# A change to a kernel

A Trainium2 kernel in raw Bass. Each change is traced through the code before it is run; then its result is given, and at the end why.

## The inputs

From the reference program:

~~~python
D_MODEL = 1024
BATCH = 1
SEQ = 256
DEPTH = 2
DEC_BATCH = 1
DEC_SEQ = 512
PAST_LEN = 128
GRID_W = 64
N_MIXERS = 2
N_RET_LAYERS = (DEPTH + 1) // 2
N_NA_LAYERS = DEPTH // 2
RET_HEADS = 4
RET_QK_DIM = D_MODEL // RET_HEADS
RET_V_DIM = 2 * D_MODEL // RET_HEADS
RET_CHUNK = 128
ROPE_THETA = 10000.0
NA_HEADS = 16
NA_HEAD_DIM = D_MODEL // NA_HEADS
NA_MAX_ROWS = 8
NA_WIN_COLS = 16
NA_Q_COLS = 16
NA_BAND_COLS = 32
N_EXPERTS = 16
EC_CAPACITY = 2
D_FF_EXPERT = D_MODEL
PLE_DIM = 256
NORM_EPS = 1e-6
kernel_name = "hybrid_retention_natten_ec_encoder"
F32 = jnp.float32
_drawn_inputs = setup_inputs
def setup_inputs(seed: int = 0) -> dict:
    key = jax.random.key(seed)
    ks = jax.random.split(key, 24)
    def nrm(k, shape, scale):
        return jax.random.normal(k, shape, F32) * scale
    def gain(k, shape):
        return 1.0 + 0.05 * jax.random.normal(k, shape, F32)
    D = D_MODEL
    base_logit = jnp.asarray(np.log(2.0 ** (5 + np.arange(RET_HEADS)) - 1.0), F32)
    return {
        "x_prompt": nrm(ks[0], (BATCH, SEQ, D), 1.0),
        "x_sample": nrm(ks[1], (DEC_BATCH, DEC_SEQ, D), 1.0),
        "p_prompt": nrm(ks[2], (DEPTH, BATCH, SEQ, PLE_DIM), 1.0),
        "p_sample": nrm(ks[3], (DEPTH, DEC_BATCH, DEC_SEQ, PLE_DIM), 1.0),
        "ret_w_in": nrm(ks[4], (N_RET_LAYERS, D, 6 * D), D ** -0.5),
        "ret_decay_logit": base_logit[None, None, :] + nrm(ks[5], (N_RET_LAYERS, 2, RET_HEADS), 0.1),
        "ret_gn_w": gain(ks[6], (N_RET_LAYERS, 2 * D)),
        "ret_w_out": nrm(ks[7], (N_RET_LAYERS, 2 * D, D), (2 * D) ** -0.5),
        "na_w_in": nrm(ks[8], (N_NA_LAYERS, D, 3 * D), D ** -0.5),
        "na_rpb": nrm(ks[9], (N_NA_LAYERS, NA_HEADS, 2 * NA_MAX_ROWS - 1, 2 * NA_WIN_COLS - 1), 0.1),
        "na_w_out": nrm(ks[10], (N_NA_LAYERS, D, D), D ** -0.5),
        "mix_norm": gain(ks[11], (DEPTH, D)),
        "ffn_norm": gain(ks[12], (DEPTH, D)),
        "ple_norm": gain(ks[13], (DEPTH, D)),
        "router_w": nrm(ks[14], (DEPTH, D, N_EXPERTS), D ** -0.5),
        "exp_w_gate": nrm(ks[15], (DEPTH, N_EXPERTS, D, D_FF_EXPERT), D ** -0.5),
        "exp_w_up": nrm(ks[16], (DEPTH, N_EXPERTS, D, D_FF_EXPERT), D ** -0.5),
        "exp_w_down": nrm(ks[17], (DEPTH, N_EXPERTS, D_FF_EXPERT, D), D_FF_EXPERT ** -0.5),
        "ple_w_up": nrm(ks[18], (DEPTH, PLE_DIM, D), PLE_DIM ** -0.5),
        "ple_w_gate": nrm(ks[19], (DEPTH, D, D), D ** -0.5),
        "final_norm": gain(ks[20], (D,)),
    }
def setup_inputs(seed=0):
    import zlib
    import numpy as np
    out = dict(_drawn_inputs(seed))
    spreads = {}
    factors = {'na_rpb': 3.38, 'ple_norm': 3.877}
    for name, (base, spread) in spreads.items():
        noise = np.random.default_rng([zlib.crc32(name.encode()), seed]).standard_normal(out[name].shape)
        drawn = base * np.exp(spread * noise) if base else spread * noise
        out[name] = __import__('jax').numpy.asarray(drawn.astype(out[name].dtype))
    for name, factor in factors.items():
        out[name] = (out[name] * factor).astype(out[name].dtype)
    return out
~~~

## The kernel

This version passes the check below. Parts that the changes do not touch are left out, as marked.

~~~python
from contextlib import ExitStack
import numpy as np
import concourse.bass as bass
from concourse import mybir
ALU = mybir.AluOpType
ACT = mybir.ActivationFunctionType
AX_X = mybir.AxisListType.X
F32 = mybir.dt.float32
F32R = mybir.dt.float32r
BF16 = mybir.dt.bfloat16
U32 = mybir.dt.uint32
P = 128
D = 1024
DT = D // P
SEQ_P, SEQ_S = 256, 512
TOK = SEQ_P + SEQ_S
TT = TOK // P
GROUPS = [(0, SEQ_P), (SEQ_P, SEQ_S)]
HALF = 512
EPS = 1e-6
# ... lines 21 to 26 stand in the diff
GRID_W = 64
NA_HEADS, NA_DH = 16, 64
QUAD = 4
QUADS = NA_HEADS // QUAD
ROWS_P, ROWS_S = SEQ_P // GRID_W, SEQ_S // GRID_W
COLS_P, COLS_S = P // ROWS_P, P // ROWS_S
# ... lines 33 to 35 left out
WIDE_S, WIDE_P = 3 * COLS_S, 3 * COLS_P
A_P = 2 * ROWS_P - 1
A0_P = RPB_A // 2 - (ROWS_P - 1)
EXPERTS = 16
# ... lines 40 to 50 left out
class Plan:
# ... lines 52 to 54 left out
    def add(self, phase, keys, passes=1):
# ... lines 56 to 64 left out
        place, first, per = self.where[phase, key]
# ... lines 66 to 68 left out
        self.eng, self.sem, self.base, self.local, self.i, self.per = eng, sem, 0, 0, 0, 0
# ... lines 70 to 111 left out
OUT_TILES = (2, 3, 4, 5, 0, 1)
# ... lines 113 to 145 left out
    for c, (steps, before) in enumerate(NA_SPLITS):
# ... lines 147 to 158 left out
    before = NA_DENSE.get(u - 1)
    ready = before[0] if before and before[1][-1] == 1 and (more or before[0][0][0] != "n") else None
    return part(u), part(u - 2), part(u - 4) if u % 2 == 0 else None, part(u - 4), dense, ready
def na_keys(more):
# ... lines 163 to 180 left out
        banks = place.get(kind, [6, 7])
        out.append((k, banks[n % len(banks)]))
# ... lines 183 to 189 stand in the diff
        def sb(name, shape, dt=F32):
            return ctx.enter_context(nc.sbuf_tensor(name, shape, dt))
        def sem(name):
            return ctx.enter_context(nc.semaphore(name))
# ... lines 194 to 196 left out
        bias_p = nc.dram_tensor("bias_p", [COLS_P, NA_HEADS, A_P, WIDE_P], F32, kind="Internal").ap()
# ... lines 198 to 200 left out
        def put(name, shape, at_kb, dt=F32):
            return nc.alloc_sbuf_tensor_at(name, shape, dt, offset=arena + int(at_kb * KB))
# ... lines 203 to 205 left out
        xt = [put(f"xt{k}", [P, DT, TOK], 96 + 24 * k, F32R) for k in range(2)]
        w_parts = [put(f"w_parts{k}", [P, 2, 2048], kb, F32R) for k, kb in enumerate((96, 112, 128, 160))]
        resid = put("resid", [P, TT, D], 144)
# ... lines 209 to 227 left out
        rw = put("rw", [P, 2, DT, EXPERTS], 95)
# ... lines 229 to 235 left out
        m_y = put("m_y", [CAP, D], 156)
# ... lines 237 to 243 stand in the diff
        e_pt = [put(f"e_pt{k}", [P, 2, TOK], 32 + 6 * k, F32R) for k in range(2)]
# ... lines 245 to 247 left out
        n_qk = [put(f"n_qk{k}", [P, 4, TOK], kb, F32R) for k, kb in enumerate((48, 188))]
# ... lines 249 to 254 left out
        n_w = [put(f"n_w{f}", [P, 2, 2048], kb, F32R) for f, kb in enumerate((48, 176))]
# ... lines 256 to 262 stand in the diff
        minus_half = sb("minus_half", [P, 8])
        lg = sb("lg", [P, 2 * RET_HEADS])
        stats = sb("stats", [P, TT, 6])
        mv = sb("mv", [P, TT, 2])
        mvr = sb("mvr", [P, TT])
# ... lines 268 to 279 left out
        bank = [ctx.enter_context(nc.psum_tensor(f"bank{b}", [P, HALF], F32)) for b in range(8)]
# ... lines 281 to 353 left out
        raw_full = [sem(f"raw_full{b}") for b in range(2)]
# ... lines 355 to 361 stand in the diff
        held = sem("held")
        x_in = [sem(f"x_in{g}") for g in range(2)]
        decay_in, first_gain_in = sem("decay_in"), sem("first_gain_in")
        const_in, bias_table, gn_in, ident_set = sem("const_in"), sem("bias_table"), sem("gn_in"), sem("ident_set")
        late_in = sem("late_in")
        gain_in = [sem(f"gain_in{b}") for b in range(2)]
        norm_sq = [sem(f"norm_sq{n}") for n in range(7)]
        norm_rs = [sem(f"norm_rs{n}") for n in range(7)]
        norm_rows = [sem(f"norm_rows{n}") for n in range(7)]
# ... lines 371 to 379 left out
        moe_exp = [sem(f"moe_exp{l}") for l in range(2)]
        moe_aff = [sem(f"moe_aff{l}") for l in range(2)]
        moe_top = [sem(f"moe_top{l}") for l in range(2)]
        moe_rows = [sem(f"moe_rows{l}") for l in range(2)]
# ... lines 384 to 399 left out
        def fill(pe, phase, key, i=0):
            b, first, per, _ = psum.get(phase, key, i)
            if first > 1 or per:
                pe.wait_ge(bank_free[b], at(first - 1, per, i))
            return bank[b], bank_full[b]
        def filled(eng, phase, key, i=0):
# ... lines 406 to 408 left out
        def matmuls_done(eng, phase, key, i=0):
            b, _, _, n = psum.get(phase, key, i)
            eng.wait_ge(bank_full[b], n)
        def drained(eng, phase, key, i=0):
            b, _, _, n = psum.get(phase, key, i)
            eng.wait_ge(bank_free[b], n)
        def split_done(eng, l, phase, c, i=0):
            eng.wait_ge(moe_wl[l], chunk_count(phase, c, i))
        def parts_used(eng, l, phase, c, i=0):
# ... lines 418 to 431 left out
        def raw_free(eng, phase, c, i=0):
            _, _, _, n = splits_n.get(phase, (c, pieces_of(phase) - 1), i)
            eng.wait_ge(part_l, n)
        def part_free(eng, phase, end_phase, c, i=0, kind=None, before=0):
# ... lines 436 to 445 left out
        def high_of_chunk(act, phase, c, i=0, dst=None, pieces=None):
            n_dmas = chunks[phase.rstrip("01") if phase[0] in "pr" else phase][c][0]
            b, first, per, _ = raw_loads.get(phase, (c, n_dmas - 1), 0)
            for k in pieces or range(pieces_of(phase)):
                if k == 0:
                    act.wait_ge(raw_full[b], at(16 * first, 16 * per, i))
                cols = piece(phase, k)
                nc.scalar.copy((d_parts[:, b, 0, :] if dst is None else dst)[:, cols], raw[:, b, cols]).then_inc(part_h, 1)
        def low_of_chunk(dve, phase, c, i=0, dst=None, pieces=None):
            b = buffer_of(phase, c)
            high, low = (d_parts[:, b, 0, :], d_parts[:, b, 1, :]) if dst is None else dst
            for k in pieces or range(pieces_of(phase)):
                cols = piece(phase, k)
# ... lines 459 to 473 left out
        def tile_rows(src, t, order):
            if not order:
                return [(src[t * P:(t + 1) * P, :], resid[:, t, :])]
            rows, cols, first, k = (ROWS_P, COLS_P, 0, t) if t < 2 else (ROWS_S, COLS_S, SEQ_P, t - 2)
            at_row = lambda r: first + r * GRID_W + k * cols
            return [(src[at_row(r):at_row(r) + cols, :], resid[r * cols:(r + 1) * cols, t, :]) for r in range(rows)]
        def normed(n, t):
            if n in (0, 1, 4):
                return {0: xn_first, 1: xn_mid, 4: xn_late}[n][t][:, :]
            return e_us[:, t, :] if n in (3, 6) else xn[:, t % 2, :]
        def nth(n, t):
# ... lines 485 to 490 stand in the diff
            return ("ret", "naout")[l] if g == 1 else f"route{l}"
# ... lines 492 to 495 left out
        def rows_stored(eng, l):
            eng.wait_ge(resid_saved[l], 16 * (TT if l else 2))
            eng.wait_ge(rows_out[l], 16 * 2)
            eng.wait_ge(sample_out[l], 16 * 4)
        block = ctx.enter_context(nc.Block())
        @block.sync
        def _(sp):
# ... lines 503 to 508 left out
            def chunk(phase, c, *srcs):
                b = buffer_of(phase, c)
                nt, n = srcs[0].shape[1], srcs[0].shape[2]
                dst = raw[:, b, 0:nt * n * len(srcs)].rearrange("p (t f) -> p t f", t=nt)
# ... lines 513 to 534 left out
            for c in range(len(RET_CHUNKS)):
                if c >= 16:
                    bias_rows(c - 16)
                if c == 2:
                    sp.dma_start(cos_t[:], rope_cos).then_inc(const_in, 16)
                    sp.dma_start(sin_t[:], rope_sin).then_inc(const_in, 16)
                    sp.dma_start(r_diff[:, :], row_minus_col).then_inc(const_in, 16)
                if c == 3:
                    sp.dma_start(resid[:, 2:TT, :], x_sample[0].rearrange("(t p) d -> p t d", p=P)).then_inc(x_in[1], 16)
                if c == 8:
# ... lines 545 to 550 stand in the diff
            def moe_loads(l, *before):
                def load(c, n, place=None):
                    place = c if place is None else place
                    w = (exp_w_gate, exp_w_up, exp_w_down)[c // 4]
                    dst = wt[:, place // 2, place % 2 * 2048:place % 2 * 2048 + 2048].rearrange("p (t f) -> p t f", t=2)
                    sp.dma_start(dst, block_of(w[l, n], 2 * (c % 4), 2, 0, D)).then_inc(slot_full[place], 16)
                if l == 0:
                    raw_free(sp, "ret", len(RET_CHUNKS) - 1)
                else:
                    raw_free(sp, "naout", 3)
                for c in range(12):
                    if c == 2:
# ... lines 563 to 568 stand in the diff
                for c in range(8):
# ... lines 570 to 633 left out
            for t in range(TT):
                sp.wait_ge(norm_rows[6], t + 1)
                sp.dma_start(outs[t], normed(6, t)).then_inc(final_out, 16)
            sp.wait_ge(final_out, 16 * TT)
        @block.gpsimd
        def _(pool):
            chain = Chain(pool, pool_step)
            gains = [mix_norm[0], ffn_norm[0], ple_norm[0], mix_norm[1], ffn_norm[1], ple_norm[1], final_norm]
            def load_gain(n):
                pool.dma_start(gain[:, n % 2, :], gains[n].rearrange("(a d) -> a d", a=1).broadcast_to([P, D]))\
                    .then_inc(gain_in[n % 2], 16)
            for m in (ident, ident16):
# ... lines 646 to 651 stand in the diff
                return nc.gpsimd.tensor_tensor(dst, meansq[:, t:t + 1], minus_half[:, 0:1], ALU.pow)
            def root(n, t):
                pool.wait_ge(norm_sq[n], nth(n, t))
                rsqrt(sumsq[:, t:t + 1], 1.0 / D, rstd[:, t:t + 1], t).then_inc(norm_rs[n], 1)
# ... lines 656 to 663 left out
            def stored_group(l, g):
                first, n = GROUPS[g]
                a, z = GROUP_TILES[g][0], GROUP_TILES[g][-1] + 1
                done, m = (sample_out if g else rows_out)[l], 1 + 3 * l
                if l:
                    rows, cols = ((ROWS_P, COLS_P), (ROWS_S, COLS_S))[g]
                    by_tile = lambda x: x[first:first + n, :].rearrange("(r t c) d -> t r c d", r=rows, c=cols)
                    pool.wait_ge(norm_sq[m], nth(m, z - 1))
                    for t in GROUP_TILES[g]:
                        pool.dma_start(by_tile(rows_summed[l])[t - a], resid[:, t, :]).then_inc(resid_saved[l], 16)
                else:
                    by_tile = lambda x: x[first:first + n, :].rearrange("(t p) d -> t p d", p=P)
                    pool.wait_ge(norm_sq[m], nth(m, z - 1))
                    pool.dma_start(rows_summed[l][first:first + n, :].rearrange("(t p) d -> p t d", p=P),
                                   resid[:, a:z, :]).then_inc(resid_saved[l], 16)
                for t in GROUP_TILES[g]:
                    pool.wait_ge(norm_rows[m], nth(m, t))
                    pool.dma_start(by_tile(rows_normed[l])[t - a], normed(m, t)).then_inc(done, 16)
            def mixture(l, order):
                rows_stored(pool, l)
                drained(pool, f"route{l}", "idx")
                def gather(e):
                    if isinstance(e, int):
                        rows = idx_t[:, e:e + 1]
                    else:
                        chain.link(nc.gpsimd.tensor_copy(idx_in[:], idx_t[:, bass.ds(e, 1)]))
                        hold(pool)
                        rows = idx_in[:, :]
# ... lines 692 to 725 left out
                rows = natural_rows if l else column_rows
# ... lines 727 to 730 left out
            def load_bias(q, g):
                rows, cols, table, w, lo = ((ROWS_P, COLS_P, bias_p, WIDE_P, 8 * WIDE_S),
                                            (ROWS_S, COLS_S, bias_s, WIDE_S, 0))[g]
                for r in range(rows):
                    a = rows - 1 - r
                    src = table[:, bass.ds(q * QUAD, QUAD), a:a + rows, :].rearrange("c h a w -> c h (a w)")
                    pool.dma_start(bias[r * cols:(r + 1) * cols, :, lo:lo + rows * w], src).then_inc(na_bias[g], 16)
            for t in range(TT):
                root(0, t)
            pool.dma_start(r_gn[:, :], ret_gn_w.broadcast_to([P, 2 * D])).then_inc(gn_in, 16)
            load_gain(1)
            for u in range(len(UNITS)):
# ... lines 743 to 749 stand in the diff
                    k = unit(u)[2] // P + t
# ... lines 751 to 756 stand in the diff
            pool.wait_ge(bias_table, 16 * (COLS_S + COLS_P))
# ... lines 758 to 760 left out
            with pool.Fori(0, QUADS - 1) as q:
                for g, last_unit in enumerate((2 * QUAD - 1, TT * QUAD - 1)):
                    drained(pool, "na", ("s", last_unit), q)
# ... lines 764 to 773 left out
        def _(act):
            def resid_wait(n, t):
# ... lines 776 to 782 stand in the diff
                elif n in (3, 6):
                    act.wait_ge(ple_add[n // 3 - 1], 2 * t + 2)
                else:
                    drained(act, "naout", ("out", t, 1))
# ... lines 787 to 797 left out
            def norm_high(n, t):
                high_columns(n, t, norm_phase(n, t), f"n{n}")
            act.wait_ge(decay_abs, 1)
            nc.scalar.activation(lgt[:, 2, :], lgt[:, 1, :], ACT.Exp, scale=-1.0).then_inc(decay_exp, 1)
# ... lines 802 to 806 left out
            def strip_exp(u):
                act.wait_ge(strip_arg, UNITS[u][0] + 1)
# ... lines 809 to 819 stand in the diff
                    act.wait_ge(ret_rot, 2 * u + j + 1)
                    nc.scalar.copy(r_qk[:, 2 * j:2 * j + 2, 0:n], r_qk_full[g][j][:, :, :])\
                        .then_inc(ret_qk_high, 1)
            def scores_high(u):
                n, nt = unit(u)[3:]
                for t in range(nt):
                    drained(act, "ret", ("s", u, t))
                    nc.scalar.copy(r_s[0][:, t, 0:n], r_s_full[:, t, 0:n]).then_inc(ret_s_high, 1)
# ... lines 828 to 833 left out
            for u in range(len(UNITS)):
                nt = unit(u)[4]
                def transposed(t):
# ... lines 837 to 843 stand in the diff
                    split_ret("v0", 0)
# ... lines 845 to 874 stand in the diff
                    b, done = filled(act, "ret", ("g", u, t))
# ... lines 876 to 983 left out
            def embedding(l):
# ... lines 985 to 1007 left out
                for t in range(TT):
# ... lines 1009 to 1019 left out
                    if l == 0 and t:
# ... lines 1021 to 1029 stand in the diff
            embedding(0)
            def product_out(phase, key, q, i=0):
                kind, k = key
                a, w = (0, SEQ_P) if kind[0] == "n" else (SEQ_P, SEQ_S)
                if kind[-1] == "k":
# ... lines 1035 to 1037 left out
                    else:
                        nc.scalar.copy(n_qk[0][:, k, a:a + w], b[:, 0:w]).then_inc(na_high, 1)
                elif kind[-1] == "v" and k % 2 == 0:
                    b, done = filled(act, phase, key, i)
                    nc.scalar.copy(n_v[:, k, :], b[:, 0:256]).then_inc(done, 1)
# ... lines 1043 to 1053 left out
            def attention(phase, q, i):
                n = len(na_units())
                for u in range(NA_STEPS):
# ... lines 1057 to 1063 left out
                    if score:
# ... lines 1065 to 1069 left out
                        nc.scalar.activation(n_p[:, u % 2, 0:w], n_s[:, u % 2, 0:w], ACT.Exp, bias=nmx[:, u % 2:u % 2 + 1],
                                             scale=-1.0,
# ... lines 1072 to 1089 left out
            for c in range(2, 4):
                high_of_chunk(act, "naout", c, dst=n_w[c - 2][:, 0, :])
            for t in OUT_TILES[2:]:
# ... lines 1093 to 1106 stand in the diff
            embedding(1)
        @block.tensor
        def _(pe):
            def transposes(phase, key, srcs, i=0, w=P):
                b, full = fill(pe, phase, key, i)
# ... lines 1112 to 1114 left out
                last.then_inc(full, 1)
            def keep_busy(phase, key, n):
                b, _ = fill(pe, phase, key)
                for _ in range(n):
# ... lines 1119 to 1128 stand in the diff
                        drained(pe, norm_phase(n, t), norm_key(n, t, c))
# ... lines 1130 to 1143 stand in the diff
                b, full = fill(pe, route_phase(l, g), ("aff", g))
                for k, t in enumerate(GROUP_TILES[g]):
                    last = nc.tensor.transpose(b[0:EXPERTS, k * P:(k + 1) * P], m_lg[l][:, t, :], ident[:, :])
                last.then_inc(full, 1)
            def part_products(parts, x, phase, keys, tiles, weights_stay, first, last, i=0, done=None, m=P):
                for n, key in enumerate(keys):
                    if first:
                        b, full = fill(pe, phase, key, i)
                    else:
                        b, full = bank[psum.get(phase, key, i)[0]], bank_full[psum.get(phase, key, i)[0]]
                    for j in range(tiles):
                        for wk, xk in ((0, 0), (1, 0), (0, 1)):
                            w = parts[wk][:, j, :]
                            y = x(xk, n, j)
                            lhs, rhs = (parts[wk][:, j, weights_stay(n)], y) if weights_stay else (y, w)
                            ins = nc.tensor.matmul(b[0:m, 0:rhs.shape[-1]], lhs, rhs,
                                                   start=(first and j == 0 and wk == xk == 0),
                                                   stop=(last and j == tiles - 1 and xk == 1))
                    if last:
                        ins.then_inc(full, 1)
                if not last and done is not None:
                    ins.then_inc(done, 1)
# ... lines 1166 to 1182 left out
            keep_busy("ret", ("qk", 0, 0), 18)
            columns_ready(0, (0, 1))
            queries_keys(0)
            for u in range(len(UNITS)):
# ... lines 1187 to 1206 stand in the diff
                    drained(pe, "ret", ("v", u, t))
                pe.wait_ge(ret_s_low, tiles_before(u) + nt)
# ... lines 1209 to 1215 stand in the diff
                    transposes("ret", ("tr", u, t), [r_og[t][:, k * P:(k + 1) * P] for k in range(4)])
                parts = chunk_parts("ret", ret_chunk_at("g1", u))
# ... lines 1218 to 1224 stand in the diff
                if u == 0:
                    columns_ready(0, GROUP_TILES[1])
# ... lines 1227 to 1230 left out
                for f in range(2):
                    parts = chunk_parts("ret", ret_chunk_at(f"o{f}", u))
                    for t in range(nt):
                        if f == 0:
                            drained(pe, "ret", ("tr", u, t))
# ... lines 1236 to 1241 stand in the diff
                keep_busy(f"route{l}", "gate", 36)
                pe.wait_ge(moe_top[l], 1)
                for key, src in (("gate", top_v), ("idx", top_f)):
                    b, full = fill(pe, f"route{l}", key)
                    nc.tensor.transpose(b[0:CAP, 0:EXPERTS], src[:, :], ident[0:EXPERTS, 0:EXPERTS]).then_inc(full, 1)
                def rows(phase, e, n):
                    pe.wait_ge(moe_rows[l], at(16, 16, n))
# ... lines 1249 to 1318 left out
            def embedding(l):
# ... lines 1320 to 1335 left out
                for t in range(TT):
                    for c in range(2):
                        drained(pe, phase, ("T2", t, c))
# ... lines 1339 to 1349 left out
            def embedding_inputs(l):
                pe.wait_ge(p_in[l], 16 * (2 if l else ROWS_P + ROWS_S))
# ... lines 1352 to 1358 stand in the diff
            units = na_units()
# ... lines 1360 to 1387 left out
            def attention(phase, q, i):
                for u in range(NA_STEPS):
# ... lines 1390 to 1397 left out
                    if score and score[1] % 2 == 0:
# ... lines 1399 to 1401 left out
                        for qk, kk in ((0, 0), (1, 0), (0, 1)):
                            for k, (b, full) in enumerate(both):
                                rows = slice(k * NA_DH, (k + 1) * NA_DH)
# ... lines 1405 to 1453 left out
                    {"lg": logits, "lt": logit_tiles, "aff": affinities}[k[:-1]](1, 1)
# ... lines 1455 to 1457 left out
        def _(dve):
            chain = Chain(dve, dve_step)
            v = nc.vector
            def scaled(n, t):
                if nth(n, t) == 1 and n == 0:
                    dve.wait_ge(first_gain_in, 16)
                elif nth(n, t) == 1:
                    dve.wait_ge(gain_in[n % 2], 16 * ((n + 1) // 2))
                dve.wait_ge(norm_rs[n], nth(n, t))
                v.scalar_tensor_tensor(out=normed(n, t), in0=resid[:, t, :], scalar=rstd[:, t:t + 1],
                                       in1=gain[:, n % 2, :], op0=ALU.mult, op1=ALU.mult)\
                    .then_inc(norm_rows[n], 1)
# ... lines 1470 to 1476 left out
            def norm_low(n, t):
                low_columns(n, t, norm_phase(n, t), f"n{n}")
# ... lines 1479 to 1566 left out
            def added(u, t, f):
                b, done = filled(dve, "ret", ("out", u, t, f))
                r = resid[:, unit(u)[2] // P + t, f * HALF:(f + 1) * HALF]
                v.tensor_tensor(r, r, b[:, :], ALU.add).then_inc(done, 1)
# ... lines 1571 to 1575 left out
            def shifted_logits(l, g):
                x, smax, _, _ = of_group(l, g)
                b, done = filled(dve, route_phase(l, g), ("lt", g))
                raw_x = b[:, 0:EXPERTS * x.shape[1]].rearrange("p (t e) -> p t e", e=EXPERTS)
                chain.link(v.tensor_reduce(smax, raw_x, AX_X, ALU.max))
                v.tensor_tensor(x, raw_x, wide(smax), ALU.subtract).then_inc(done, 1)
                drained(dve, route_phase(l, g), ("lt", g))
# ... lines 1583 to 1589 stand in the diff
            def by_expert(l, g):
                b, done = filled(dve, route_phase(l, g), ("aff", g))
# ... lines 1592 to 1608 stand in the diff
                    chain.link(v.match_replace(out=a, in_to_replace=top_v[:, c:c + 8], in_values=a, imm_value=-1.0))
            def sample_rows():
                s = slice(0, CAP_S)
                chain.link(v.tensor_copy(top_f[:, s], top_i[:, s]))
                chain.link(v.tensor_scalar(top_f[:, s], top_f[:, s], float(SEQ_P), None, ALU.add))
            def gates_and_rows(l):
                s = slice(CAP_S, CAP)
                v.tensor_copy(top_f[:, s], top_i[:, s]).then_inc(moe_top[l], 1)
                for key, dst in (("gate", gate_t), ("idx", idx_t)):
                    b, done = filled(dve, f"route{l}", key)
                    v.tensor_copy(dst[:, :], b[0:CAP, 0:EXPERTS]).then_inc(done, 1)
# ... lines 1620 to 1631 left out
            for u in range(LAST):
                nt = unit(u)[4]
                low_ret("v1", u)
                if u == 0:
                    queries_low(0)
# ... lines 1637 to 1647 stand in the diff
                    for t in (2, 3):
                        norm_low(0, t)
# ... lines 1650 to 1673 left out
                queries_low(u + 1)
# ... lines 1675 to 1687 stand in the diff
            for t in (4, 5):
                norm_low(1, t)
# ... lines 1690 to 1698 left out
            eight_best(0, 1, 0)
            gated(LAST, 1)
            transposed(LAST, 0)
            eight_best(0, 1, 1)
# ... lines 1703 to 1724 stand in the diff
            gates_and_rows(0)
            def mixture(l, order):
                def low(phase, key, i, parts, c, count):
# ... lines 1728 to 1730 left out
                    v.tensor_tensor(parts[1][:, k, 0:CAP], b[:, 0:4 * CAP].rearrange("p (f n) -> p f n", f=4),
                                    parts[0][:, k, 0:CAP].bitcast(F32), ALU.subtract).then_inc(done, 1)
                def splits(phase, i, *cs):
                    for c in cs:
                        dve.wait_ge(moe_wh[l], chunk_count(phase, c, i))
                        k = LAST_DOWN[c] if phase == "down" else c % 12
                        v.tensor_tensor(w_parts[c % RING][:, 1, :], wt[:, k // 2, k % 2 * 2048:k % 2 * 2048 + 2048],
                                        w_parts[c % RING][:, 0, :].bitcast(F32), ALU.subtract).then_inc(moe_wl[l], 1)
# ... lines 1739 to 1911 left out
            def closed(t, f):
                b, done = filled(dve, "naout", ("out", t, f))
                r = resid[:, t, f * HALF:(f + 1) * HALF]
                v.tensor_tensor(r, r, b[:, :], ALU.add).then_inc(done, 1)
            for t in (2, 3):
                closed(t, 0)
# ... lines 1918 to 1953 stand in the diff
                eight_best(1, 0, k)
# ... lines 1955 to 1979 left out
def kernel(**inputs):
# ... lines 1981 to 1983 left out
    arrays, args = {}, []
# ... lines 1985 to 1990 stand in the diff
    for name, rows in (("y_prompt", SEQ_P), ("y_sample", SEQ_S)):
        args.append(nc.dram_tensor(name, (1, rows, D), F32, kind="ExternalOutput").ap())
# ... lines 1993 to 1995 left out
~~~

## The check

Each version is built for the chip and then run in the instruction-level simulator with its race detector on. The run must end, and the outputs must be finite and agree with the reference within bounds. A version can fail by a data race, a semaphore race, a deadlock, NaN or inf, wrong values, a read of memory that it has not written, or a refusal by the build. The simulator fills memory that was never written with NaN and refuses most reads of bytes that still belong to an earlier tile. The race detector takes semaphore waits and drains, with what follows from them, as order. Queue order serves between TensorE's matmuls and transposes, except in the row-tile case below; on another engine it does not order a compute instruction's write after an earlier compute instruction's read, whatever the distance. It also counts as data races, when nothing orders them, two engines on one PSUM bank and 32-partition quadrant, reads included; two matmuls from different row tiles of one tiling mode into one bank and quadrant; and two Pool instructions in which different Q7 cores both read or both write the same 16 partitions, the cores being counted from each operand's start partition. A wait on an engine's compute instruction covers its earlier compute instructions. Most reads of SBUF or PSUM bytes last written under another tensor's name are refused, padding included.

## Change 1, to the kernel above

~~~diff
--- before.py
+++ after.py
@@ -21,6 +21,7 @@
 RET_HEADS, RET_DK, RET_DV = 4, 256, 512
 UNITS = [(0, 0), (0, 1), (1, 0), (1, 1), (2, 0), (2, 1), (3, 1), (3, 0)]
 LAST = len(UNITS) - 1
+ROUTED = LAST
 GROUP_TILES = [(0, 1), (2, 3, 4, 5)]
 STRIP = SEQ_S + SEQ_S - P
 STRIP0 = SEQ_S - P
@@ -183,7 +184,7 @@
     return out
 def build(nc, x_prompt, x_sample, p_prompt, p_sample, ret_w_in, ret_decay_logit, ret_gn_w, ret_w_out,
           na_w_in, na_rpb_padded, na_w_out, mix_norm, ffn_norm, ple_norm, router_w, exp_w_gate, exp_w_up,
-          exp_w_down, ple_w_up, ple_w_gate, final_norm, rope_cos, rope_sin, row_minus_col, col_mask,
+          exp_w_down, ple_w_up, ple_w_gate, final_norm, rope_cos, rope_sin, row_minus_col, col_mask, ffn_columns,
           y_prompt, y_sample):
     ctx = ExitStack()
     with ctx:
@@ -237,7 +238,7 @@
         m_y2 = put("m_y2", [CAP, D], 148)
         m_xt = [put(f"m_xt{k}", [P, DT, P], 176 + 4 * k, F32R) for k in range(2)]
         m_hidt = [put(f"m_hidt{k}", [P, DT, P], 184 + 4 * k, F32R) for k in range(2)]
-        m_at = [[put(f"m_at{l}{g}", [EXPERTS, GROUPS[g][1]], kb + 2 - 2 * g) for g in range(2)]
+        m_at = [[put(f"m_at{l}{g}", [2 * EXPERTS, GROUPS[g][1]], kb + 2 - 2 * g) for g in range(2)]
                 for l, kb in enumerate((188, 196))]
         m_lg = [put(f"m_lg{l}", [P, TT, EXPERTS], kb) for l, kb in enumerate((191, 199))]
         e_w = [put(f"e_w{c}", [P, 2, 2048], kb, F32R) for c, kb in enumerate((16, 74, 176, 16, 32))]
@@ -256,7 +257,9 @@
         ident = sb("ident", [P, P])
         ident16 = sb("ident16", [P, P], BF16)
         mask = sb("mask", [P, MASK_W], BF16)
-        rw_parts = [sb(f"rw_parts{k}", [P, 2, DT, EXPERTS], F32R) for k in range(2)]
+        rw_parts = sb("rw_parts", [P, 2, DT, 2 * EXPERTS], F32R)
+        rw_gain = sb("rw_gain", [P, 2, DT])
+        two = sb("two", [2 * EXPERTS, EXPERTS])
         sumsq = sb("sumsq", [P, 8])
         meansq = sb("meansq", [P, 8])
         rstd = sb("rstd", [P, 8])
@@ -355,7 +358,7 @@
         part_h, part_l = sem("part_h"), sem("part_l")
         part_used = sem("part_used")
         norm_hi = [sem(f"norm_hi{n}") for n in range(6)]
-        rw_h, rw_l = sem("rw_h"), sem("rw_l")
+        rw_scaled, rw_h, rw_l = sem("rw_scaled"), sem("rw_h"), sem("rw_l")
         ret_th, ple_th, na_th = sem("ret_th"), [sem(f"ple_th{l}") for l in range(2)], sem("na_th")
         na_tl = sem("na_tl")
         dve_step, pool_step = sem("dve_step"), sem("pool_step")
@@ -485,6 +488,12 @@
             return (t + 4) % TT + 1 if n in (1, 4) else t + 1
         def norm_phase(n, t):
             return "naout" if n == 4 else "route0" if n == 1 and t < 2 else "ret"
+        def added_up(eng, n, t):
+            for f in range(2):
+                if n == 1:
+                    drained(eng, "ret", ("out", LAST, t, f) if t < 2 else ("out", LAST - 1, t - 2, f))
+                else:
+                    drained(eng, "naout", ("out", t, f))
         def norm_key(n, t, c):
             return f"n{n}", t, c
         def route_phase(l, g):
@@ -545,6 +554,7 @@
                     sp.dma_start(mask[:], col_mask.bitcast(BF16)).then_inc(late_in, 16)
                     sp.dma_start(rw[:, :, :, :].rearrange("p l t e -> p (l t) e"),
                                  router_w.rearrange("l (t p) e -> p (l t) e", p=P)).then_inc(late_in, 16)
+                    sp.dma_start(rw_gain[:].rearrange("p l t -> p (l t)"), ffn_columns).then_inc(late_in, 16)
                 if c >= 2:
                     raw_free(sp, "ret", c - 2)
                 chunk("ret", c, *ret_chunk(c))
@@ -563,6 +573,7 @@
                         matmuls_done(sp, *before)
                     if c == 6:
                         sp.wait_ge(sample_out[l], 16 * 4)
+                        sp.wait_ge(moe_rows[l], 16)
                     if c == 10:
                         sp.wait_ge(moe_rows[l], 16)
                     load(c, 0)
@@ -646,6 +657,9 @@
                 chain.link(nc.gpsimd.memset(m[:], 0.0))
                 nc.gpsimd.affine_select(out=m[:], in_=m[:], compare_op=ALU.not_equal, fill=1.0, base=0,
                                         pattern=[[-1, P]], channel_multiplier=1).then_inc(ident_set, 1)
+            pool.wait_ge(ident_set, 1)
+            nc.gpsimd.tensor_tensor(two[:, :], ident[0:2 * EXPERTS, 0:EXPERTS], ident[0:2 * EXPERTS, EXPERTS:2 * EXPERTS],
+                                    ALU.add).then_inc(ident_set, 1)
             chain.link(nc.gpsimd.memset(minus_half[:], -0.5))
             def rsqrt(src, scale, dst, t):
                 chain.link(nc.gpsimd.tensor_scalar(meansq[:, t:t + 1], src, scale, EPS, ALU.mult, ALU.add))
@@ -743,7 +757,6 @@
                 if u == LAST:
                     for t in GROUP_TILES[1]:
                         root(1, t)
-                    stored_group(0, 1)
                 for t in range(unit(u)[4]):
                     n = tiles_before(u) + t
                     pool.wait_ge(ret_var, n + 1)
@@ -751,6 +764,7 @@
                     rsqrt(mv[:, k, 1:2], 1.0, mvr[:, k:k + 1], k).then_inc(ret_rstd, 1)
             for t in GROUP_TILES[0]:
                 root(1, t)
+            stored_group(0, 1)
             stored_group(0, 0)
             mixture(0, 0)
             embedding(0)
@@ -776,7 +790,7 @@
                 if n == 0:
                     act.wait_ge(x_in[0 if t < 2 else 1], 16)
                 elif n == 1:
-                    drained(act, "ret", ("out", LAST - (t >= 2), t - 2 * (t >= 2), 1))
+                    added_up(act, 1, t)
                 elif n in (2, 5):
                     first = ROWS_P if t < 2 else ROWS_S
                     act.wait_ge(resid_in[t], 16 * (first + n // 3))
@@ -809,11 +823,14 @@
                 nc.scalar.activation(r_strip[:, :], r_strip[:, :], ACT.Exp).then_inc(strip_set, 1)
             def logit_rows(l, g):
                 b, done = filled(act, route_phase(l, g), ("lg", g))
-                nc.scalar.copy(m_at[l][g][:, :], b[0:EXPERTS, 0:GROUPS[g][1]]).then_inc(done, 1)
+                nc.scalar.copy(m_at[l][g][:, :], b[0:2 * EXPERTS, 0:GROUPS[g][1]]).then_inc(done, 1)
             def exponents(l, g):
+                n = 1 + 3 * l
                 act.wait_ge(moe_sub[l], 2 - g)
-                x = m_lg[l][:, GROUP_TILES[g][0]:GROUP_TILES[g][-1] + 1, :]
-                nc.scalar.activation(x, x, ACT.Exp).then_inc(moe_exp[l], 1)
+                act.wait_ge(norm_rs[n], nth(n, GROUP_TILES[g][-1]))
+                for t in GROUP_TILES[g]:
+                    nc.scalar.activation(m_lg[l][:, t, :], m_lg[l][:, t, :], ACT.Exp, scale=rstd[:, t:t + 1])\
+                        .then_inc(moe_exp[l], 1)
             def queries_high(u):
                 g, n = unit(u)[1], unit(u)[3]
                 for j in range(2):
@@ -837,7 +854,7 @@
                     b, _ = filled(act, "ret", ("tr", u, t))
                     nc.scalar.copy(r_ot[0][:, :, t * P:(t + 1) * P],
                                    b[:, :].rearrange("p (f n) -> p f n", f=4)).then_inc(ret_th, 1)
-                if u == LAST:
+                if u == ROUTED:
                     squares(1, 2)
                     squares(1, 3)
                 if u == 0:
@@ -845,30 +862,32 @@
                     strip_exp(0)
                     squares(0, 2)
                     squares(0, 3)
-                if u == 1:
-                    act.wait_ge(late_in, 2 * 16)
-                    nc.scalar.copy(rw_parts[0][:], rw[:]).then_inc(rw_h, 1)
+                if u == 2:
+                    act.wait_ge(rw_scaled, 1)
+                    nc.scalar.copy(rw_parts[:, :, :, 0:EXPERTS].rearrange("p l t e -> p (l t) e"),
+                                   rw[:].rearrange("p l t e -> p (l t) e")).then_inc(rw_h, 1)
                 split_ret("v1", u)
                 if u == 0:
                     queries_high(0)
                     squares(0, 4)
                     squares(0, 5)
-                if u == LAST:
+                if u == ROUTED:
                     squares(1, 4)
                     squares(1, 5)
                 split_ret("g0", u)
                 for t in range(nt):
                     b, _ = filled(act, "ret", ("v", u, t))
                     nc.scalar.copy(r_v[0][:, t, :], b[:, :]).then_inc(ret_v_high, 1)
-                if u in (0, LAST):
+                if u in (0, ROUTED):
                     for t in GROUP_TILES[1]:
-                        norm_high(int(u == LAST), t)
+                        norm_high(int(u == ROUTED), t)
                 scores_high(u)
                 split_ret("g1", u)
                 if u < LAST:
                     split_ret("qk0", u + 1)
                 else:
                     split_ret("o0", u)
+                if u == ROUTED:
                     logit_rows(0, 1)
                     exponents(0, 1)
                 for t in range(nt):
@@ -1021,9 +1040,9 @@
                         high_columns(n + 1, t - 1, phase, "T3")
                     squares(n + 1, t)
             for t in range(2):
+                norm_high(1, t)
+            for t in range(2):
                 squares(1, t)
-            for t in range(2):
-                norm_high(1, t)
             logit_rows(0, 0)
             exponents(0, 0)
             mixture(0, 0)
@@ -1093,14 +1112,14 @@
                 attended(t)
             act.wait_ge(na_tl, TT)
             for t in OUT_TILES[0:4]:
+                norm_high(4, t)
                 squares(4, t)
-                norm_high(4, t)
             logit_rows(1, 1)
             exponents(1, 1)
             for t in OUT_TILES[4:]:
+                norm_high(4, t)
+            for t in OUT_TILES[4:]:
                 squares(4, t)
-            for t in OUT_TILES[4:]:
-                norm_high(4, t)
             logit_rows(1, 0)
             exponents(1, 0)
             mixture(1, 1)
@@ -1119,10 +1138,14 @@
                     nc.tensor.transpose(b[:, 0:P], ident[:, :], ident[:, :])
             def norm_columns(n, tiles):
                 for t in tiles:
-                    pe.wait_ge(norm_rows[n], nth(n, t))
+                    if n == 0:
+                        pe.wait_ge(norm_rows[n], nth(n, t))
+                    else:
+                        added_up(pe, n, t)
+                    rows = normed(n, t) if n == 0 else resid[:, t, :]
                     for c in range(2):
                         transposes(norm_phase(n, t), norm_key(n, t, c),
-                                   [normed(n, t)[:, (4 * c + k) * P:(4 * c + k + 1) * P] for k in range(4)])
+                                   [rows[:, (4 * c + k) * P:(4 * c + k + 1) * P] for k in range(4)])
             def columns_ready(n, tiles):
                 for t in tiles:
                     for c in range(2):
@@ -1130,14 +1153,19 @@
             def logits(l, g):
                 columns_ready(1 + 3 * l, GROUP_TILES[g])
                 first, n = GROUPS[g]
-                part_products([rw_parts[k][:, l, :, :] for k in range(2)], lambda k, m, j: xt[k][:, j, first:first + n],
-                              route_phase(l, g), [("lg", g)], DT, lambda m: slice(0, EXPERTS), True, True, m=EXPERTS)
+                b, full = fill(pe, route_phase(l, g), ("lg", g))
+                for j in range(DT):
+                    for k in range(2):
+                        last = nc.tensor.matmul(b[0:2 * EXPERTS, 0:n], rw_parts[:, l, j, :], xt[k][:, j, first:first + n],
+                                                start=(j == k == 0), stop=(j == DT - 1 and k == 1))
+                last.then_inc(full, 1)
             def logit_tiles(l, g):
                 drained(pe, route_phase(l, g), ("lg", g))
+                pe.wait_ge(ident_set, 3)
                 b, full = fill(pe, route_phase(l, g), ("lt", g))
                 for k in range(len(GROUP_TILES[g])):
-                    last = nc.tensor.transpose(b[:, k * EXPERTS:(k + 1) * EXPERTS], m_at[l][g][:, k * P:(k + 1) * P],
-                                               ident[0:EXPERTS, 0:EXPERTS])
+                    last = nc.tensor.matmul(b[:, k * EXPERTS:(k + 1) * EXPERTS], m_at[l][g][:, k * P:(k + 1) * P],
+                                            two[:, :], start=True, stop=True)
                 last.then_inc(full, 1)
             def affinities(l, g):
                 pe.wait_ge(moe_aff[l], 2 - g)
@@ -1187,20 +1215,20 @@
                 h, g, first, n, nt = unit(u)
                 columns = lambda k, t, j: xt[k][:, j, first + t * P:first + (t + 1) * P]
                 two_chunks("v", u, [("v", u, t) for t in range(nt)], columns)
-                if u in (0, LAST):
-                    norm_columns(int(u == LAST), (2, 3))
+                if u in (0, ROUTED):
+                    norm_columns(int(u == ROUTED), (2, 3))
                 pe.wait_ge(ret_qk_low, 2 * u + 2)
                 queries = [r_qk[:, 0:2, 0:n], r_qk_low[g][0]]
                 keys = [r_qk[:, 2:4, 0:n], r_qk_low[g][1]]
                 for t in range(nt):
                     part_products([x[:, :, t * P:(t + 1) * P] for x in keys], lambda k, a, j: queries[k][:, j, :], "ret",
                                   [("s", u, t)], 2, lambda a: slice(0, P), True, True)
-                if u in (0, LAST):
-                    norm_columns(int(u == LAST), (4, 5))
+                if u in (0, ROUTED):
+                    norm_columns(int(u == ROUTED), (4, 5))
                 gates = [("g", u, t) for t in range(nt)]
                 part_products(chunk_parts("ret", ret_chunk_at("g0", u)), columns, "ret", gates, 4, None, True, False, 0,
                               part_used)
-                if u == LAST:
+                if u == ROUTED:
                     pe.wait_ge(rw_l, 1)
                     logits(0, 1)
                 for t in range(nt):
@@ -1209,7 +1237,7 @@
                 for t in range(nt):
                     part_products(r_v, lambda k, a, j: r_s[k][:, j, t * P:(t + 1) * P], "ret", [("o", u, t)], nt, None,
                                   True, True)
-                    if u == LAST and t == 0:
+                    if u == ROUTED and t == 0:
                         logit_tiles(0, 1)
                 def gated(t):
                     pe.wait_ge(ret_og, tiles_before(u) + t + 1)
@@ -1218,7 +1246,7 @@
                 for t in range(nt):
                     part_products(parts, lambda k, n, j: xt[k][:, 4 + j, first + t * P:first + (t + 1) * P],
                                   "ret", gates[t:t + 1], 4, None, False, True)
-                    if u == LAST and t == 0:
+                    if u == ROUTED and t == 0:
                         affinities(0, 1)
                     if t:
                         gated(t - 1)
@@ -1236,6 +1264,7 @@
                         part_products(parts, lambda k, a, j: r_ot[k][:, j, t * P:(t + 1) * P], "ret",
                                       [("out", u, t, f)], 4, None, True, True)
             def mixture(l):
+                keep_busy(f"route{l}", ("lg", 0), 20)
                 logits(l, 0)
                 logit_tiles(l, 0)
                 affinities(l, 0)
@@ -1352,7 +1381,6 @@
                 for j in range(TT // 2):
                     transposes(f"inputs{l}", ("pt", j), [e_p[:, 2 * j + t, k * P:(k + 1) * P] for k in range(2)
                                                          for t in range(2)])
-            keep_busy("route0", ("n1", 0, 0), 20)
             norm_columns(1, (0, 1))
             mixture(0)
             embedding(0)
@@ -1583,7 +1611,7 @@
                 dve.sem_inc(moe_sub[l], 1)
             def normalised(l, g):
                 x, _, ssum, srec = of_group(l, g)
-                dve.wait_ge(moe_exp[l], 2 - g)
+                dve.wait_ge(moe_exp[l], 4 if g else 6)
                 chain.link(v.tensor_reduce(ssum, x, AX_X, ALU.add))
                 chain.link(v.reciprocal(srec, ssum))
                 v.tensor_tensor(x, x, wide(srec), ALU.mult).then_inc(moe_aff[l], 1)
@@ -1592,17 +1620,17 @@
                 n = GROUPS[g][1]
                 if l:
                     rows, cols = ((ROWS_P, COLS_P), (ROWS_S, COLS_S))[g]
-                    dst = m_at[l][g][:, :].rearrange("e (r t c) -> e t r c", r=rows, c=cols)
+                    dst = m_at[l][g][0:EXPERTS, :].rearrange("e (r t c) -> e t r c", r=rows, c=cols)
                     src = b[0:EXPERTS, 0:n].rearrange("e (t r c) -> e t r c", r=rows, c=cols)
                     for t in range(n // P):
                         last = v.tensor_copy(dst[:, t], src[:, t])
                 else:
-                    last = v.tensor_copy(m_at[l][g][:, :], b[0:EXPERTS, 0:n])
+                    last = v.tensor_copy(m_at[l][g][0:EXPERTS, :], b[0:EXPERTS, 0:n])
                 last.then_inc(done, 1)
                 drained(dve, route_phase(l, g), ("aff", g))
             def eight_best(l, g, k):
                 c, n = (k * 8 if g else CAP_S + k * 8), (CAP_P, CAP_S)[g]
-                a = m_at[l][g][:, :]
+                a = m_at[l][g][0:EXPERTS, :]
                 chain.link(v.max(out=top_v[:, c:c + 8], in_=a))
                 chain.link(v.max_index(out=top_i[:, c:c + 8], in_max=top_v[:, c:c + 8], in_values=a))
                 if k * 8 + 8 < n:
@@ -1637,11 +1665,16 @@
                     for t in (4, 5):
                         scaled(0, t)
                 if u == 1:
+                    dve.wait_ge(late_in, 3 * 16)
+                    rows = rw[:].rearrange("p l t e -> p (l t) e")
+                    v.tensor_tensor(rows, rows, rw_gain[:].rearrange("p l (t a) -> p (l t) a", a=1)
+                                    .broadcast_to([P, 2 * DT, EXPERTS]), ALU.mult).then_inc(rw_scaled, 1)
+                if u == 2:
                     dve.wait_ge(rw_h, 1)
-                    v.tensor_tensor(rw_parts[1][:].rearrange("p l t e -> p (l t e)"),
-                                    rw[:].rearrange("p l t e -> p (l t e)"),
-                                    rw_parts[0][:].rearrange("p l t e -> p (l t e)").bitcast(F32), ALU.subtract)\
-                        .then_inc(rw_l, 1)
+                    v.tensor_tensor(rw_parts[:, :, :, EXPERTS:2 * EXPERTS].rearrange("p l t e -> p (l t) e"),
+                                    rw[:].rearrange("p l t e -> p (l t) e"),
+                                    rw_parts[:, :, :, 0:EXPERTS].rearrange("p l t e -> p (l t) e").bitcast(F32),
+                                    ALU.subtract).then_inc(rw_l, 1)
                 low_ret("g0", u)
                 values_low(u)
                 if u == 0:
@@ -1675,13 +1708,9 @@
                 low_ret("v0", u + 1)
                 for t in range(nt):
                     added(u, t, 1)
-            scaled(1, 2)
             low_ret("v1", LAST)
-            scaled(1, 3)
             low_ret("g0", LAST)
             values_low(LAST)
-            for t in (4, 5):
-                scaled(1, t)
             for t in (2, 3):
                 norm_low(1, t)
             decayed(LAST)
@@ -1703,22 +1732,26 @@
             transposed(LAST, 1)
             low_ret("o1", LAST)
             eight_best(0, 1, 2)
+            scaled(1, 2)
+            scaled(1, 3)
             for t in range(2):
                 added(LAST, t, 0)
             eight_best(0, 1, 3)
+            scaled(1, 4)
+            scaled(1, 5)
             for t in range(2):
                 added(LAST, t, 1)
             eight_best(0, 1, 4)
             for t in range(2):
-                scaled(1, t)
+                norm_low(1, t)
+            scaled(1, 0)
+            scaled(1, 1)
+            shifted_logits(0, 0)
             eight_best(0, 1, 5)
-            for t in range(2):
-                norm_low(1, t)
+            normalised(0, 0)
             for k in (6, 7):
                 eight_best(0, 1, k)
-            shifted_logits(0, 0)
             sample_rows()
-            normalised(0, 0)
             by_expert(0, 0)
             for k in range(CAP_P // 8):
                 eight_best(0, 0, k)
@@ -1918,36 +1951,39 @@
             for t in (0, 1):
                 attended(t)
             closed(2, 1)
+            closed(3, 1)
+            closed(4, 0)
+            norm_low(4, 2)
             scaled(4, 2)
-            closed(3, 1)
+            closed(4, 1)
+            norm_low(4, 3)
             scaled(4, 3)
-            for t in (4, 5):
-                closed(t, 0)
-                norm_low(4, t - 2)
-                closed(t, 1)
-                scaled(4, t)
+            closed(5, 0)
+            closed(5, 1)
             norm_low(4, 4)
+            norm_low(4, 5)
             closed(0, 0)
-            norm_low(4, 5)
+            scaled(4, 4)
+            shifted_logits(1, 1)
+            scaled(4, 5)
+            normalised(1, 1)
             closed(1, 0)
-            shifted_logits(1, 1)
-            normalised(1, 1)
-            closed(0, 1)
             by_expert(1, 1)
             for k in range(2):
                 eight_best(1, 1, k)
+            closed(0, 1)
+            for k in (2, 3, 4):
+                eight_best(1, 1, k)
             closed(1, 1)
-            scaled(4, 0)
-            eight_best(1, 1, 2)
-            scaled(4, 1)
-            eight_best(1, 1, 3)
+            eight_best(1, 1, 5)
             for t in range(2):
                 norm_low(4, t)
-            for k in range(4, 7):
-                eight_best(1, 1, k)
+            scaled(4, 0)
+            scaled(4, 1)
             shifted_logits(1, 0)
+            eight_best(1, 1, 6)
+            normalised(1, 0)
             eight_best(1, 1, 7)
-            normalised(1, 0)
             sample_rows()
             by_expert(1, 0)
             for k in range(CAP_P // 8):
@@ -1985,6 +2021,7 @@
     given = {name: np.ascontiguousarray(inputs[name]) for name in _INS}
     given["na_rpb"] = np.pad(given["na_rpb"].reshape(-1), RPB_PAD)
     given.update(shape_constants())
+    given["ffn_norm_columns"] = np.ascontiguousarray(given["ffn_norm"].reshape(2 * DT, P).T)
     for name, a in given.items():
         arrays[f"in_{name}"] = a
         args.append(nc.dram_tensor(f"in_{name}", a.shape, mybir.dt.from_np(a.dtype), kind="ExternalInput").ap())
~~~

### Trace

**Step 1. The diff in order.**
- `ROUTED = LAST` (7) names the routing unit; `build` gains the argument `ffn_columns`.
- `m_at` grows from 16 to 32 partitions at the same offsets and bytes per partition.
- `rw_parts` becomes one `[P,2,DT,32]` tensor; `rw_gain` and `two` are new.
- Semaphore `rw_scaled` and helper `added_up` are new.
- SP: a third DMA on `late_in`; an extra `moe_rows` wait at `c == 6`.
- Pool: `two` is built with a third `ident_set` increment; `stored_group(0, 1)` moves later.
- ACT: `squares` waits through `added_up`; `logit_rows` copies 32 rows; `exponents` runs per tile with `scale=rstd`; the router split moves to u=2; `norm_high` precedes `squares`.
- PE: router columns are transposed from `resid`; logits use a 32-wide stationary; `logit_tiles` is a matmul with `two`; `keep_busy` moves.
- DVE: `moe_exp` counts become 4 and 6, `rw` is scaled in place, and the `scaled`/`norm_low`/`closed` order changes.
- Host: `ffn_norm_columns` is appended.

**Step 2. Is the algebra still the router's?** The logits were (resid · rstd · gain) @ W. Now `rw` is multiplied by gain, resid is transposed raw, and rstd enters as `ACT.Exp, scale=rstd[:, t:t + 1]` after the row maximum is subtracted. rstd is positive, so the maximum sits at the same expert and the softmax is unchanged. The host array `reshape(2 * DT, P).T` puts element (p, l*8+t) at ffn_norm[l, t*128+p]. That matches the router load's `(t p)` and `(l t)`. Norm 1 uses ffn_norm[0] and norm 4 uses ffn_norm[1], matching `rw_parts[:, l, j, :]`. The argument lands after `col_mask` provided that is the last shape constant, which is not printed; the old signature has it last.

**Step 3. The 32-row logits.** For j=0, k=0 `start` is true; for j=7, k=1 `stop` is true; 16 matmuls go to `b[0:32, 0:n]`, with n=512 filling exactly one bank. Rows 0-15 hold Whigh·(xhigh+xlow), rows 16-31 Wlow·(xhigh+xlow). `two[r, e]` is `ident[r, e] + ident[r, 16+e]`, which is 1 at r=e and r=16+e, so the second matmul adds the halves. Contraction is over 32 partitions in both operands, output `[128,16]`. Each matmul has `start=True` and its own 16 columns. The Trainium skill's PSUM page says a first matmul clears bits and leaves data, so earlier tiles survive because nothing accumulates on them. All use the row tile at partition 0.

**Step 4. Who writes `two`, and are the counts safe?** The affine_select of `ident` increments to 1, that of `ident16` to 2, the add to 3. `pool.wait_ge(ident_set, 1)` needs the first; both producers are on Pool in queue order, so no other increment can supply it. The Pool add reads and writes from partition 0 with every operand, so each Q7 core stays on its own partitions. PE has `pe.wait_ge(ident_set, 3)` before its first use. Unseen waits at 1 or 2 keep their meaning, since the third increment comes after.

**Step 5. The router weights.** Three DMAs give 48, and `dve.wait_ge(late_in, 3 * 16)` takes the full sum. Could another waiter still ask for 32? No such line is printed. DVE at u=1 scales `rw` and increments `rw_scaled`; ACT at u=2 waits, copies, increments `rw_h`; DVE at u=2 waits and subtracts. ACT's copy precedes `split_ret("v1", 2)`, and DVE's `low_ret("v1", 2)` precedes its wait, so there is no circle. PE waits `rw_l` at unit 7. The write of columns 16-31 and the read of 0-15 are disjoint. The merge `(l t)` has strides 256 and 32, so it is one dimension. `rw` occupies 95-96 KB; whether an unprinted tensor lies over it at u=2 cannot be seen.

**Step 6. PE reading `resid`.** For tile 2 at unit 7, `added_up` waits for `("out", 6, 0, 0)` and `("out", 6, 0, 1)` to be drained; tile 5 uses index 3. `added` increments the drain on the very add that writes resid. Tiles 0 and 1 wait for unit 7's. The adds at the end of DVE's u=6 trip depend on no unit-7 transpose, hence no loop.

**Step 7. rstd.** `nth(1, 5)` = 9%6+1 = 4 and `nth(1, 1)` = 6, so ACT waits until every root of the group is finished. The next writer is root(2, t), behind `norm_sq[2]`, incremented by a later ACT instruction, which covers ACT's reads. DVE's reads in `scaled` are covered because rows are stored before the mixture. `moe_exp` gets 4 increments for g=1, then 2: thresholds 4 and 6 are exact.

**Step 8. Late `scaled` against overwrites of `resid`.** `w_parts[3]` covers 160-176 KB, resid tiles 4 and 5 lie at 160-168. Previously PE's transposes depended on `scaled`; that chain is gone. Does anything replace it? ACT enters `mixture` after `exponents(0, 0)`, which waits `moe_sub` at 2. DVE raises that in `shifted_logits(0, 0)`, after `scaled(1, 0)` and `scaled(1, 1)` and hence after all six. Layer 1 places `scaled(4, 0)`, `scaled(4, 1)` before `shifted_logits(1, 0)` likewise. DVE's own low write waits on `moe_wh` from ACT, so the order returns to DVE.

**Step 9. Pool and SP cycles.** With `stored_group(0, 1)` after the roots, the unit-7 `ret_rstd` is not held behind late `scaled` calls. It then waits `norm_rows` 1 to 4 from DVE, whose `scaled(1, 2..5)` need only roots already done. SP's wait for `moe_rows` 16 at `c == 6` is the gather of expert 0, which needs rows stored and `idx`; neither needs chunks 6 to 11.

**Step 10. Layer-0 tail.** ACT: `norm_high(1, 0..1)`, squares, `logit_rows(0, 0)`, exponents. DVE: `norm_low`, `scaled(1, 0..1)`, `shifted_logits(0, 0)`, `eight_best` 5, `normalised`. Each wait points at an earlier item of the other queue. `keep_busy` on the `("lg", 0)` bank first waits for that bank's previous drain through `fill` and increments nothing; the real fill follows on PE.

**Step 11. Layer-1 tail.** `norm_low(4, 2)` follows closed(2, 1); `scaled(4, 2)` needs squares(4, 2), now behind norm_high(4, 2), which needs only PE. `shifted_logits(1, 1)` precedes `closed(1, 0)`; if PE puts another output into that bank before `lt`, DVE and PE would wait on each other. PE's order and the `naout` banks are left out, so this cannot be settled. Rounds 0-1, 2-4, 5, 6, 7 run once each. Where `squares` puts its discarded output is also unprinted.

**Step 12. Space and rows.** The parts stay 2 KiB; `rw_gain` and `two` add 64 bytes each. `by_expert` and `eight_best` are narrowed to `[0:EXPERTS]`, so rows 16-31 never reach the top-k.

**Step 13. Weighing.** No printed line gives a fault. The riskiest new access is the late DVE read of `resid` in `scaled`, closed by `act.wait_ge(moe_sub[l], 2 - g)` with `shifted_logits` placed after the last `scaled`. What remains is the unprinted bank order of `naout`, where a deadlock is possible. The forecast is a pass.

Verdict before the run: it passes the check (chance of passing: 77 in 100).

### Result

The version passed the check.

## Why change 1 passed

A near version deadlocked:

~~~text
DeadlockException: Deadlock detected!
simulate(): machine quiescent with 11 timeline(s) still parked — deadlock:
  Core 0: DVE waits for PL, PL waits for DVE.
  The program has branches, so an instruction said to be still to come may never run.
  Core 0: DVE is stuck at I-12307 (TensorScalarPtr, kernel.py:1587): ret_rstd (Sem198) is 22 and must be >= 23. PL I-948 (TensorTensor, kernel.py:666) would add 1, but comes 5 instructions after I-938, where PL is stuck; 1 more instruction would add to it.
[cut]
~~~

From that version to this one:

~~~diff
--- before.py
+++ after.py
@@ -758,5 +758,4 @@
                     for t in GROUP_TILES[1]:
                         root(1, t)
-                    stored_group(0, 1)
                 for t in range(unit(u)[4]):
                     n = tiles_before(u) + t
@@ -766,4 +765,5 @@
             for t in GROUP_TILES[0]:
                 root(1, t)
+            stored_group(0, 1)
             stored_group(0, 0)
             mixture(0, 0)
@@ -1734,8 +1734,10 @@
             eight_best(0, 1, 2)
             scaled(1, 2)
+            scaled(1, 3)
             for t in range(2):
                 added(LAST, t, 0)
             eight_best(0, 1, 3)
-            scaled(1, 3)
+            scaled(1, 4)
+            scaled(1, 5)
             for t in range(2):
                 added(LAST, t, 1)
@@ -1745,6 +1747,4 @@
             scaled(1, 0)
             scaled(1, 1)
-            scaled(1, 4)
-            scaled(1, 5)
             shifted_logits(0, 0)
             eight_best(0, 1, 5)
~~~

The easiest break was on Pool at the last unit. `stored_group(0, 1)` ends in `pool.wait_ge(norm_rows[m], nth(m, t))`, and `norm_rows[1]` is raised only by DVE's `scaled(1, t)`. The change moves `scaled(1, 2)` to `scaled(1, 5)` behind `gated(LAST, 1)`. In the near version `stored_group(0, 1)` still stood in Pool's `if u == LAST:` branch, ahead of the loop whose `rsqrt` ends in `.then_inc(ret_rstd, 1)`.

The units before the last hold 22 tiles, four of two and four of four less the last unit's two. The message fits: `ret_rstd` is 22 and DVE needs 23. Pool's `pow` for that tile is I-948, 5 instructions behind I-938, where Pool is stuck. The part of the message shown names neither I-938's source line nor its semaphore; it is likely the first row store waiting on `norm_rows[1]`.

In this version `stored_group(0, 1)` follows both that loop and the `root(1, t)` calls for `GROUP_TILES[0]`, so Pool issues the last `ret_rstd` increments first. That placement removes the deadlock. The reordered `scaled` calls cannot alone: in both versions all follow `gated(LAST, 1)`; that variant was not run. The rule comes from the code and the message.

On a chip. No chip run of this version is shown, and a pass in the simulator leaves that open.

The trace in hindsight. The forecast was right, and step 9 decided it: "the unit-7 `ret_rstd` is not held behind late `scaled` calls" is what the near version's run confirms.

Step 9 has one false phrase: "need only roots already done". `scaled(1, 2)` has `nth` 1, so it also waits `gain_in[1]` for 16, which `load_gain(1)` supplies before Pool's unit loop, and `scaled(1, 4)` and `scaled(1, 5)` follow `added(LAST, t, 0)` on DVE's queue. The conclusion stands.

Steps 2, 5 and 11 rested partly on left-out lines: the argument order after `col_mask`, what lies over `rw` and who else waits `late_in`, and the `naout` bank order with the output of `squares`. The pass settles these for the checked run, the possible deadlock of step 11 included.

To carry over. When work on one engine is moved later, find each wait on its semaphore in another engine's queue, and check that nothing behind that wait feeds an instruction ahead of the moved work.
